# A change to a kernel

A Trainium2 kernel in raw Bass. Each change is traced through the code before it is run; then its result is given, and at the end why.

## The inputs

From the reference program:

~~~python
D_MODEL = 1024
BATCH = 1
SEQ = 256
DEPTH = 1
GRID_W = 64
CTX_LEN = 256
MIX_W = D_MODEL
F_GROUPS = 4
F_DIM = D_MODEL // 8
FOURIER_W = F_GROUPS * F_DIM
GDN_HEADS = 4
GDN_DK = D_MODEL // 8
GDN_DV = D_MODEL // 8
QK_W = GDN_HEADS * GDN_DK
V_W = GDN_HEADS * GDN_DV
IN_W = FOURIER_W + 2 * QK_W + 2 * V_W + 4 * GDN_HEADS
SHORT_CONV = 3
CHUNK = 64
D_FF = ((8 * D_MODEL // 3 + 127) // 128) * 128
EPS = 1e-6
DEPTH_2 = 2
N_MIXERS = 2
N_LAYERS_A = (DEPTH_2 + 1) // 2
N_LAYERS_B = DEPTH_2 // 2
PLE_DIM = 256
CONV_A_WIDTH = 3
D_RNN = D_MODEL
LRU_BLOCK = 256
N_LRU_BLOCKS = D_RNN // LRU_BLOCK
CONV_B_WIDTH = 4
RG_C = 8.0
N_GROUPS = 4
EXPERTS_PER_GROUP = 8
N_EXPERTS = N_GROUPS * EXPERTS_PER_GROUP
TOP_K = 2
D_EXPERT = 512
ROUTE_BLOCK = 128
_drawn_inputs = setup_inputs
def setup_inputs(seed=0):
    out = dict(first_inputs(seed))
    for name, value in second_inputs(seed + 1).items():
        if name != "x":
            out[name + "_2"] = value
    return out
def setup_inputs(seed=0):
    import zlib
    import numpy as np
    out = dict(_drawn_inputs(seed))
    spreads = {}
    factors = {'b_rgate_b_2': 59.177,
     'b_igate_b_2': 31.412,
     'b_router_group_2': 5.198,
     'b_router_expert_2': 4.119,
     'norm_ple_2': 3.757,
     'b_ple_gate_2': 31.043}
    for name, (base, spread) in spreads.items():
        noise = np.random.default_rng([zlib.crc32(name.encode()), seed]).standard_normal(out[name].shape)
        drawn = base * np.exp(spread * noise) if base else spread * noise
        out[name] = __import__('jax').numpy.asarray(drawn.astype(out[name].dtype))
    for name, factor in factors.items():
        out[name] = (out[name] * factor).astype(out[name].dtype)
    return out
~~~

## The kernel

This version passes the check below. Parts that the changes do not touch are left out, as marked.

~~~python
import math
import numpy as np
import concourse.bass as bass
from concourse import mybir
F32 = mybir.dt.float32
F32R = mybir.dt.float32r
I32 = mybir.dt.int32
U32 = mybir.dt.uint32
ALU = mybir.AluOpType
ACT = mybir.ActivationFunctionType
AX = mybir.AxisListType.X
P = 128
D = 1024
KT = D // P
SEQ = 256
NH = SEQ // P
HEADS = 4
# ... lines 18 to 25 left out
E = N_GROUPS * PER_GROUP
LOGITS = 8 + E
DE = 512
SLOTS = 32
TOGETHER = P // SLOTS
QUADS = E // TOGETHER
EXPERT_CHUNKS = 3 * E
# ... lines 33 to 35 left out
LOAD_SLOTS = 4
EXPERT_SLOTS = 10
EXPERT_RINGS = (0, 1, None, None, None, 5, 2, 4, 3, None)
CHUNK = 4096
NEG = -1e30
LN_EXP, SILU, SIGMOID, GELU, EXP, SQRT = (
# ... lines 42 to 45 left out
def layout(items):
    at, out = 0, {}
    for name, n in items:
        out[name] = (at, n)
        at += n
    return out, at
# ... lines 52 to 56 left out
    ("w_router", 2 * KT * LOGITS), ("b_router", 2 * LOGITS),
])
# ... lines 59 to 65 stand in the diff
         ("w_in_b", 2, CHUNK), ("gates", 2, CHUNK), ("w_in_y", 2, CHUNK), ("w_out_b", 2, CHUNK), ("moe1", 0, 0),
         ("ple1", 2, CHUNK)]
N_DENSE = sum(count for _, count, _ in DENSE)
# ... lines 69 to 80 stand in the diff
        return use["ada2b"] + 4
    return use[f"ada{part}"] + i if i < first else use[f"ada{part}b"] + i - first
# ... lines 83 to 85 left out
    quad, at = divmod(q, 3 * TOGETHER)
# ... lines 87 to 100 left out
    first, n, use, at = {}, 0, {}, 0
    for name, count, _ in DENSE:
        first[name] = n
# ... lines 104 to 111 left out
    for part in (1, 2):
        for c in range(4):
            free[first[f"ada{part}"] + c] = ("dense_full", ada_use(use, part, max(0, 2 * c - 1)) + 1)
    for c, last in enumerate((4, 8, 10, 12, 14)):
        free[first["w_in"] + c] = ("dense_full", use["kv"] + last)
    free[first["fourier"]] = ("dense_full", use["dft_y"] + 2)
    for stage, users, per, n_chunks in (("w_out", "w_out", 2, 2), ("w_up", "up", 2, 11), ("w_in_a", "in_a", 2, 6),
                                        ("w_out_a", "out_a", 2, 2), ("w_in_b", "in_b", 2, 2), ("w_out_b", "out_b", 2, 2)):
# ... lines 120 to 140 left out
    for name, count, _ in DENSE:
# ... lines 142 to 184 left out
FIRST, USE, FREE, SLOT, ARRIVAL, LOAD_AFTER, SPLITS, HIGH_SLOT, HIGH_AFTER, LOW_DONE, HALVED = plan()
# ... lines 186 to 192 left out
SEMAPHORES = [
    "param_load", "const_load", "token_load", "mask_load", "sq_added", "out_store",
    "zeroed", "c_cols", "dve_step", "act_step",
# ... lines 196 to 202 stand in the diff
    "o_sq", "o_ss", "o_rstd", "cat_ready", "conv_ready", "ffn_silu", "c_sb",
    "tok_mm", "tok_sb", "gate_ready", "mask_ready", "lg_mm", "route_dve", "route_act", "rank_mm", "route_ready",
# ... lines 205 to 211 left out
def build(nc, t):
    S = {name: nc.alloc_semaphore(name) for name in SEMAPHORES}
# ... lines 214 to 216 left out
        at = nc.sbuf_base - 4 * int(np.prod(shape[1:]))
# ... lines 218 to 222 left out
    bank = [nc.alloc_psum_tensor(f"bank{b}", [P, 512], F32) for b in range(8)]
    hT = nc.alloc_sbuf_tensor("hT", [P, KT, SEQ], F32)
    rates = nc.alloc_sbuf_tensor("rates", [P, 16], F32)
    xn = both_ways("xn", [P, KT, 2, SEQ])
    params = both_ways("params", [P, PARAMS_N])
    consts = nc.alloc_sbuf_tensor("consts", [P, CONSTS_N], F32)
    gains = nc.alloc_sbuf_tensor("gains", [P, 5, KT], F32)
    flag = nc.alloc_sbuf_tensor("flag", [P, 1], I32)
    work = both_ways("work", [P, WORK_N])
    mod = nc.alloc_sbuf_tensor("mod", [P, 48, 2], F32)
    spare = both_ways("spare", [P, CHUNK])
    ring.append(spare)
    def par(name, a=0, size=None):
        at, n = PARAMS[name]
        return params[:, at + a:at + (n if size is None else a + size)]
    def con(name):
        at, n = CONSTS[name]
        return consts[:, at:at + n]
    def wk(name, size=None, off=0):
        at, n = WORK[name]
        return work[:, at + off:at + off + (size or n)]
# ... lines 244 to 246 left out
    ident, ones, strict = con("ident"), con("ones"), con("strict")
    cums = [con("upper"), con("lower")]
    kc = wk("kc").rearrange("p (h s t) -> p h s t", h=HEADS, s=2)
    vc = wk("vc").rearrange("p (h s t) -> p h s t", h=HEADS, s=2)
    qc = wk("qc").rearrange("p (h t) -> p h t", h=HEADS)
    ktok = wk("ktok").rearrange("p (u h d) -> p u h d", u=4, h=HEADS)
    vtok = wk("vtok").rearrange("p (u h d) -> p u h d", u=4, h=HEADS)
    ctxT = wk("ktok").rearrange("p (k t) -> p k t", k=KT)
    zs = wk("zs").rearrange("p (h t) -> p h t", h=HEADS)
    cat = wk("cat").rearrange("p (k t) -> p k t", k=KT)
# ... lines 257 to 263 stand in the diff
    tmat = grouped(ring[LOAD_SLOTS][:])
    blocks, solved, half_u, half_v = (ring[LOAD_SLOTS - 1][:, 1024 * i:1024 * i + 1024] for i in range(4))
    half_u, half_v = grouped(half_u), grouped(half_v)
    side = wk("oT").rearrange("p (u h t) -> p u h t", u=4, h=HEADS)
    p5, p6 = grouped(ring[1][:, 3072:4096]), grouped(ring[2][:, 0:2048])
    vnew = ring[2][:, 2048:3072].rearrange("p (d h t) -> p d h t", d=2, h=HEADS)
    kd, wt = (ring[i][:, 0:3072].rearrange("p (e h t) -> p e h t", e=6, h=HEADS) for i in range(2))
    attnT = wk("dtmp", 2048).rearrange("p (e h t) -> p e h t", e=4, h=HEADS)
    qd = wk("dtmp", 2048, 2048).rearrange("p (e h t) -> p e h t", e=4, h=HEADS)
    xv = [wk("vc").rearrange("p (u h t) -> p u h t", u=4, h=HEADS), vtok]
    egk = [wk("kc").rearrange("p (u h t) -> p u h t", u=4, h=HEADS), ktok]
    outer = wk("masks", 256, 256)
# ... lines 276 to 282 stand in the diff
        return slice(P * (u % 2), P * (u % 2) + P)
    sq2 = wk("dtmp").rearrange("p (k s t) -> p k s t", k=KT, s=2)
# ... lines 285 to 295 left out
    beta = wk("small", 32, 64).rearrange("p (u c) -> p u c", u=4)
    glog = wk("small", 32, 96).rearrange("p (u c) -> p u c", u=4)
# ... lines 298 to 366 left out
    def expert_arrived(eng, layer, q):
        place = q % EXPERT_SLOTS
        r = EXPERT_RINGS[place]
        if r is None:
            before = layer * sum(transfers(x) for x in range(place, EXPERT_CHUNKS, EXPERT_SLOTS))
        else:
            before = ARRIVAL[FIRST[f"moe{layer}"] + r] // 16 - 1
        if q in first_full:
            eng.wait_ge(S[first_full[q]], 16 * (layer + 1))
        eng.wait_ge(S[expert_slots[place][1]], 16 * (before + sum(transfers(x) for x in range(place, q + 1, EXPERT_SLOTS))))
# ... lines 377 to 380 left out
    def arrived(eng, n, half=1):
        if n in HALVED and half == 0:
            eng.wait_ge(S["half_full"], 16 * (HALVED.index(n) + 1))
# ... lines 384 to 389 left out
    def released(eng, n):
        eng.wait_ge(S[f"dense_free{n % BANKS}"], n // BANKS + 1)
# ... lines 392 to 394 left out
    def _(sp):
# ... lines 396 to 402 left out
        seen = 0
# ... lines 404 to 509 left out
    def _(pe):
        mm = nc.tensor.matmul
        count = {}
        def signal(ins, name):
            ins.then_inc(S[name], 1)
            count[name] = count.get(name, 0) + 1
            return count[name]
# ... lines 517 to 533 left out
        def dense_split(use, tiles, x, ready=None, n_k=KT, width=512):
# ... lines 535 to 546 left out
        def first_uses(uses, x, ready, step=None, between=None, together=0):
# ... lines 548 to 572 left out
        def projection(stage, chunk, uses, x, ready, ahead=None, between=None, step=None, together=0):
# ... lines 574 to 593 left out
        for _ in range(3):
# ... lines 595 to 623 left out
        def ada_rows(part, m):
            n = ada_use(USE, part, max(0, 2 * m - 1))
            w = arrived(pe, FIRST[f"ada{part}"] + m)
            if n >= BANKS:
                released(pe, n - BANKS)
            assert signal(rows_of(bank[n % BANKS], w), "dense_full") == n + 1
        def ada_columns(part, m):
            row = late_row if (part, m) == (2, 3) else ada_row[part][:, m % 2]
            released(pe, ada_use(USE, part, max(0, 2 * m - 1)))
            dense(ada_use(USE, part, min(2 * m + 2, 7)), [
                (P * i, P * i + P, [(row[:, P * i:P * i + P], con("sel"))]) for i in range(4)])
        def ada_step(part, m):
            if m < 4:
                ada_rows(part, m)
            if m:
                ada_columns(part, m - 1)
        idle_products(3)
        both = [[x[:, k].rearrange("p s t -> p (s t)") for k in range(KT)] for x in (xh2, xn)]
# ... lines 642 to 696 left out
        def token_major(stage, x, readers={}):
            for u in range(4):
                if u in readers:
                    pe.wait_ge(S[readers[u][0]], readers[u][1])
                s, half = u // 2, u % 2
                n = USE[stage] + u
                released(pe, n - BANKS)
                for h in range(HEADS):
                    last = nc.tensor.transpose(bank[n % BANKS][:, P * h:P * h + P], x[:, h, s, P * half:P * half + P], ident)
                assert signal(last, "dense_full") == n + 1
        for x, name in enumerate(("cos_c", "nsin_c")):
            dense(USE["dft_w"] + x, [(0, 512, [(fo(name), fo("w_f"))])])
        def heads(out, left, right, start=True, stop=True):
# ... lines 710 to 716 stand in the diff
        def key_products(u, b):
            keys = [kc[:, h, u // 2, columns_of(u)] for h in range(HEADS)]
# ... lines 719 to 771 stand in the diff
        for b in range(4):
            released(pe, USE["dft_b"] + b)
# ... lines 774 to 777 left out
        for m in (1, 2):
            ada_step(2, m)
# ... lines 780 to 809 stand in the diff
        for s in range(2):
            pe.wait_ge(S["join_act"], s + 1 + 2)
            pe.wait_ge(S["join_dve"], s + 1 + 2)
            for d in range(2):
                for i, (_, u, h) in enumerate(of_half(s, d)):
                    known = side[first, u, h] if d == 0 else tmat[first, d, u, h, first]
                    last = mm(bank[4 + 2 * s + d][second, 64 * i:64 * i + 64], amat[first, d, u, h, second], known,
                              start=True, stop=True)
                signal(last, "join_mm")
# ... lines 819 to 831 stand in the diff
                pe.wait_ge(S["egk_ready"], EGK_ORDER.index(e) + 1)
# ... lines 833 to 837 left out
        for s in range(2):
            pe.wait_ge(S["join_act"], s + 1 + 6)
# ... lines 840 to 899 left out
        ready = norm_input(late)
# ... lines 901 to 1148 left out
        ready = next_input()
# ... lines 1150 to 1194 left out
    def bc(ap, shape):
        for _ in range(len(shape) - len(ap.shape)):
            ap = ap.unsqueeze(len(ap.shape))
        return ap.to_broadcast(shape)
    @block.scalar
    def _(act):
        count = {}
        def signal(ins, name):
            ins.then_inc(S[name], 1)
            count[name] = count.get(name, 0) + 1
            return count[name]
        def after(ins):
            act.wait_ge(S["act_step"], signal(ins, "act_step"))
# ... lines 1208 to 1239 left out
        def scaled_input(at=None, out=xh):
# ... lines 1241 to 1252 left out
        def functions(name):
            if held.get("set") != name:
                act.preload_act_table_set(name)
            held["set"] = name
# ... lines 1257 to 1265 left out
        signal(act.activation(nlt[1], nlt[1], ACT.Exp, scale=-1.0), "lru_exp")
        act.wait_ge(S["const_load"], 16)
        act.wait_ge(S["token_load"], 32)
        for i in range(4):
            pair = slice(2 * i, 2 * i + 2)
# ... lines 1271 to 1286 left out
        act.dma_start(wk("masks", MASKS_N), t["masks"]).then_inc(S["mask_load"], 16)
        act.wait_ge(S["rate_mm"], 1)
# ... lines 1289 to 1308 left out
        signal(act.activation(gtmp[1], gtmp[1], ACT.Exp, scale=-1.0), "ab_act")
        def to_sbuf(stage, b, out):
            full(USE[stage] + b)
            free(act.activation(out, bank[(USE[stage] + b) % BANKS][:], ACT.Copy), USE[stage] + b)
        for a in range(6):
# ... lines 1314 to 1318 left out
            if a in (0, 1):
                to_sbuf("z", a, wk("zs", 512, 512 * a))
        to_sbuf("u", 1, wk("oT", 512, 512))
        for x in range(2):
# ... lines 1323 to 1343 stand in the diff
                full(n)
                if m >= 2:
# ... lines 1346 to 1375 stand in the diff
            x = bank[2 * s][:].rearrange("p (d u h t) -> p d u h t", d=2, u=2, h=HEADS)
            act.activation(side[high_block, u, :, low], x[high_block, 0], ACT.Identity, scale=-1.0)
            act.activation(tmat[high_block, 1, u, :, low], x[high_block, 1], ACT.Identity, scale=-1.0)
            signal(act.activation(tmat[low, 0, u, :, high_block], x[low, 0], ACT.Identity, scale=-1.0), "join_act")
        low, high_block = slice(0, 64), slice(64, 128)
        for s in range(2):
            act.wait_ge(S["join_mm"], 2 * s + 1 + 8)
# ... lines 1383 to 1385 left out
        for s in range(2):
            act.wait_ge(S["join_mm"], 2 * s + 1 + 12)
# ... lines 1388 to 1443 left out
        for i in range(4):
# ... lines 1445 to 1447 left out
            pair = slice(2 * i, 2 * i + 2)
# ... lines 1449 to 1453 left out
        act.activation(rstd_sq, rstd_sb, ACT.Exp, scale=-1.0)
        signal(act.activation(rstd_sb, rstd_sb, ACT.Exp, scale=-0.5), "rstd_ready")
# ... lines 1456 to 1591 left out
        for half in range(2):
# ... lines 1593 to 1613 left out
            for b in range(2):
                pair = slice(4 * half + 2 * b, 4 * half + 2 * b + 2)
# ... lines 1616 to 1624 left out
    def _(pool):
        pool.memset(flat(19552, KT * 32), 0.0).then_inc(S["zeroed"], 1)
        n_split = [0]
        def split_low(chunks):
            for _ in range(chunks):
                n = SPLITS[n_split[0]]
                for i, (a, b) in enumerate(parts_of(n)):
# ... lines 1632 to 1635 left out
                    pool.tensor_tensor(rv(w), w, rv(high_store[HIGH_SLOT[n]][:, a:b]), ALU.subtract).then_inc(S["w_low"], 1)
# ... lines 1637 to 1639 left out
        pool.memset(solved, 0.0).then_inc(S["tt_zero"], 1)
        pool.memset(ring[LOAD_SLOTS][:], 0.0).then_inc(S["tt_zero"], 1)
        pool.wait_ge(S["mask_load"], 16)
# ... lines 1643 to 1655 stand in the diff
            pool.tensor_tensor(qd[:, e], qd[:, e], qc[:, :, columns_of(u)], ALU.mult).then_inc(S["qd_ready"], 1)
        for u in range(4):
            released(pool, USE["vtok"] + u)
        for d in range(2):
# ... lines 1660 to 1665 stand in the diff
        pool.wait_ge(S["tt_zero"], 3)
# ... lines 1667 to 1676 left out
        pool.wait_ge(S["gc_exp"], 1)
        pool.wait_ge(S["gate_cols"], 3)
        for u in range(4):
            released(pool, USE["ktok"] + u)
        pool.wait_ge(S["dense_full"], ada_use(USE, 2, 1) + 1)
        for e in range(6):
            d, u = e % 2, token_of(e // 2, e % 2)
            pool.tensor_tensor(kd[:, e], ktok[:, u], bc(kdc[:, d, u], shape), ALU.mult).then_inc(S["kd_ready"], 1)
        for e in EGK_ORDER:
            d, u = e % 2, token_of(e // 2, e % 2)
            pool.tensor_tensor(egk[d][:, u], ktok[:, u], bc(begc[:, d, u], shape), ALU.mult).then_inc(S["egk_ready"], 1)
# ... lines 1688 to 1701 left out
    def _(dve):
        v = nc.vector
        count = {}
        def signal(ins, name):
            ins.then_inc(S[name], 1)
            count[name] = count.get(name, 0) + 1
            return count[name]
        def after(ins):
            dve.wait_ge(S["dve_step"], signal(ins, "dve_step"))
# ... lines 1711 to 1716 left out
        def low(x, high, name):
# ... lines 1718 to 1724 left out
        def weights_low(n, halves=(0, 1)):
            for half in halves:
# ... lines 1727 to 1731 left out
                v.tensor_tensor(rv(w), w, rv(high_store[HIGH_SLOT[n]][:, a:b]), ALU.subtract).then_inc(S["w_low_dve"], 1)
# ... lines 1733 to 1746 left out
        def residual(gain, then=None):
            roots()
            for k in range(KT + 1):
# ... lines 1750 to 1752 left out
                    signal(v.scalar_tensor_tensor(tmp[:, k % 4], yT[:, k], gain(k), rstd, ALU.mult, ALU.mult), "dve_step")
                if k:
                    dve.wait_ge(S["dve_step"], count["dve_step"] - (1 if k < KT else 0))
# ... lines 1756 to 1767 left out
        def ada_step(part, m):
            first = USE[f"ada{part}"]
            if m < 4:
                n = first + max(0, 2 * m - 1)
                x = full(n)
                if m >= 2:
                    dve.wait_ge(S["dense_full"], first + 2 * m - 1)
                free(v.tensor_copy(ada_row[part][:, m % 2], x[:]), n)
            if m:
                n = first + min(2 * m, 7)
                x = full(n)[:].rearrange("p (i c) -> p i c", i=4)[:, :, 0:2]
                at = 4 * (4 * part + m - 1)
                free(v.tensor_tensor(mod[:, at:at + 4], x, bc(par("b_ada", at, 4), [P, 4, 2]), ALU.add), n)
# ... lines 1781 to 1864 left out
        for i in range(8):
# ... lines 1866 to 1868 left out
            if i == 7:
                dve.wait_ge(S["rate_mm"], 2)
# ... lines 1871 to 1882 left out
        def square_qk(a):
            dve.wait_ge(S["silu_ready"], 4 if a < 4 else 10)
# ... lines 1885 to 1908 left out
        shape = [P, HEADS, P]
# ... lines 1910 to 1964 stand in the diff
        for j in range(31):
            n, w = 31 - j, j + 1
            x = outer[:, 0:n * w].rearrange("p (r c) -> p r c", r=n)
# ... lines 1968 to 1985 stand in the diff
            dve.wait_ge(S["join_mm"], 2 * s + 2)
            x = bank[5 + 2 * s][fourth].rearrange("p (d u h t) -> p d u h t", d=2, u=2, h=HEADS)
            signal(v.tensor_copy(p5[fourth, :, 2 * s:2 * s + 2], x), "join_dve")
        dve.wait_ge(S["tt_zero"], 3)
        for s in range(2):
            dve.wait_ge(S["join_mm"], 2 * s + 2 + 4)
# ... lines 1992 to 1997 left out
        for s in range(2):
            dve.wait_ge(S["join_mm"], 2 * s + 2 + 8)
            x = bank[5 + 2 * s][high_rows].rearrange("p (u h t) -> p u h t", u=2, h=HEADS)
            signal(v.tensor_copy(p6[high_rows, 1, 2 * s:2 * s + 2], x), "join_dve")
        for s in range(2):
# ... lines 2003 to 2008 stand in the diff
                dve.wait_ge(S["ds_mm"], 2 * n + d + 1)
# ... lines 2010 to 2017 left out
        dve.wait_ge(S["silu_ready"], 11)
# ... lines 2019 to 2077 left out
        for j in range(KT):
# ... lines 2079 to 2085 left out
            if j % 2:
                n = USE["in_a"] + 3 * (j // 2) + 2
                x = full(n)
                pair = slice((j - 1) % 4, (j - 1) % 4 + 2)
# ... lines 2090 to 2099 left out
        def add_output(stage, layer):
            for b in range(4):
                n = USE[stage] + b
                x = full(n)
                pair = slice(2 * b, 2 * b + 2)
# ... lines 2105 to 2109 left out
        def moe(layer):
# ... lines 2111 to 2115 left out
            bias = par("b_router", LOGITS * layer, LOGITS)
# ... lines 2117 to 2138 left out
            pair = [P, 2, NH, E]
# ... lines 2140 to 2330 left out
        def scans(j):
# ... lines 2332 to 2334 left out
            dve.wait_ge(S["dve_step"], count["dve_step"])
# ... lines 2336 to 2371 left out
def columns(v):
    v = v.reshape(-1, P)
    return np.ascontiguousarray(v.T)
def constants():
# ... lines 2376 to 2379 left out
    parts = {
        "ident": np.eye(P), "upper": np.triu(np.ones((P, P))), "lower": np.tril(np.ones((P, P))),
        "strict": np.triu(np.ones((P, P)), 1), "ones": np.ones((P, P)), "sel": sel,
        "iota": np.broadcast_to(np.arange(SLOTS), (P, SLOTS)),
# ... lines 2384 to 2391 stand in the diff
    dft = {"cos_c": np.cos(c), "nsin_c": -np.sin(c), "cos_l": tiles(np.cos(l) * norm), "sin_l": tiles(np.sin(l) * norm)}
    return consts, masks, {k: v.reshape(P, -1).astype(np.float32) for k, v in dft.items()}
_ORDER = ["x", "ctx", "p", "params", "consts", "masks", "dense", "w_gate", "w_up", "w_down"]
def kernel(**inputs):
# ... lines 2396 to 2398 left out
    consts, masks, dft = constants()
    each = lambda v: np.broadcast_to(v.reshape(1, -1), (P, v.size))
    w_in, conv = a["w_in"][0], a["w_qkv_conv"][0]
    both = np.stack([a["c"][0], a["c_ctx"]], 1)
# ... lines 2403 to 2453 left out
~~~

## The check

Each version is built for the chip and then run in the instruction-level simulator with its race detector on. The run must end, and the outputs must be finite and agree with the reference within bounds. A version can fail by a data race, a semaphore race, a deadlock, NaN or inf, wrong values, a read of memory that it has not written, or a refusal by the build. The simulator fills memory that was never written with NaN and refuses most reads of bytes that still belong to an earlier tile.

## Change 1, to the kernel above

~~~diff
--- before.py
+++ after.py
@@ -59,7 +59,7 @@
 CONSTS, CONSTS_N = layout([
     ("ident", P), ("upper", P), ("lower", P), ("strict", P), ("ones", P), ("sel", P), ("iota", SLOTS), ("iota1", SLOTS), ("eps", 1),
 ])
-MASKS, MASKS_N = layout([("neg", 2 * P)])
+MASKS, MASKS_N = layout([("keep", 2 * P)])
 FOURIER, FOURIER_N = layout([("cos_c", P), ("nsin_c", P), ("w_f", 4 * P), ("cos_l", 2 * SEQ), ("sin_l", 2 * SEQ)])
 DENSE = [("ada0", 4, CHUNK), ("w_in", 5, CHUNK), ("fourier", 1, FOURIER_N), ("ada1", 4, CHUNK), ("ada2", 4, CHUNK), ("w_out", 2, CHUNK), ("w_up", 11, CHUNK),
          ("w_down", 8, FT * P), ("w_in_a", 6, CHUNK), ("w_out_a", 2, CHUNK), ("moe0", 0, 0), ("ple0", 2, CHUNK),
@@ -69,12 +69,12 @@
 SPLIT = ("w_in", "w_out", "w_up", "w_down", "w_in_a", "w_out_a", "ple0", "w_in_b", "w_in_y", "ple1")
 EARLY_ADA, LATE_ADA = (2, 0), (3, 1)
 SPARE_RING = RING
-USES = [("ada0", 4), ("kv", 8), ("q", 2), ("z", 2), ("u", 2), ("dft_w", 2), ("vtok", 4), ("ktok", 4), ("ada1", 3), ("dft_b", 4),
-        ("ada1b", 5), ("ada2", 1), ("dft_y", 2), ("ada2b", 5),
+USES = [("ada0", 4), ("kv", 8), ("q", 2), ("z", 2), ("u", 2), ("dft_w", 2), ("ada1", 2), ("vtok", 4), ("ktok", 4), ("dft_b", 4),
+        ("ada1b", 6), ("ada2", 1), ("dft_y", 2), ("ada2b", 5),
         ("w_out", 4), ("ada2c", 2), ("up", FT), ("down", 4), ("in_a", 12), ("out_a", 4), ("ple0", 4), ("in_b", 4), ("gates0", 8), ("in_y0", 2), ("gates1", 8), ("in_y1", 2),
         ("out_b", 4), ("ple1", 5)]
 def ada_use(use, part, i):
-    first = (None, 3, 1)[part]
+    first = (None, 2, 1)[part]
     if part == 2 and i in (5, 7):
         return use["ada2c"] + i // 7
     if part == 2 and i == 6:
@@ -196,7 +196,7 @@
     "sq_ready", "ss_ready", "rstd_ready", "xn_scaled", "xn_ready", "h_ready", "dense_full",
     "rate_mm", "ab_sb", "ab_act", "ab_dve", "silu_ready",
     "qk_sq", "qk_ss", "qk_rstd", "qk_norm",
-    "gate_cols", "gc_exp", "kk_mm", "g_rows", "b_rows", "g_diff", "g_masked", "decay", "qd_exp", "att_exp",
+    "gate_cols", "gc_exp", "kk_mm", "g_rows", "b_rows", "rows_sb", "g_diff_dve", "packed", "packed_pool", "decay", "qd_exp", "att_exp", "att_masked", "qk_sb",
     "at_ready", "qk_mm", "att_ready", "solved", "tt_zero", "diag_act", "diag_pool", "scaled_v", "qd_ready",
     "kd_ready", "egk_ready",
     "join_mm", "join_act", "join_dve", "w_mm", "w_sb", "vn_mm", "vn_sb", "o_mm", "ds_mm", "s_ready",
@@ -257,7 +257,7 @@
     uT = wk("oT").rearrange("p (g t) -> p g t", g=4)
     state = wk("S").rearrange("p (d h e) -> p d h e", d=2, h=HEADS)
     oT = wk("oT").rearrange("p (h t) -> p h t", h=HEADS)
-    neg = wk("masks", 2 * P).rearrange("p (d t) -> p d t", d=2)
+    keep = wk("masks", 2 * P).rearrange("p (d t) -> p d t", d=2)
     def grouped(ap, t=P):
         return ap.rearrange("p (d u h t) -> p d u h t", d=2, u=4, h=HEADS) if t else ap.rearrange("p (d u h) -> p d u h", d=2, u=4)
     amat = grouped(xn[:].rearrange("p k s t -> p (k s t)"))
@@ -276,7 +276,12 @@
     gcs, gexps = wk("masks", 96, 512), wk("masks", 96, 608)
     gcol, gtot, gdiff = (grouped(wk("masks", 32, 512 + 32 * i), 0) for i in range(3))
     egcol, egl, kdc = (grouped(wk("masks", 32, 608 + 32 * i), 0) for i in range(3))
-    begc = grouped(wk("masks", 32, 704), 0)
+    begc = gneg = grouped(wk("masks", 32, 704), 0)
+    rows_sb = wk("S", 3 * P, 512).rearrange("p (x t) -> p x t", x=3)
+    qk_sb = wk("kc", 1024).rearrange("p (u h t) -> p u h t", u=2, h=HEADS)
+    packed = half_v
+    BY_DVE = (1, 3)
+    row_bank, key_bank, beta_bank = (0, 1, 3, 6, 0, 1, 7, 4), (4, 5, 3, 6), (2, 7, 2, 5)
     def token_of(n, d):
         return 2 * (n // 2) + (n % 2 if d == 0 else 1 - n % 2)
     def columns_of(u):
@@ -710,7 +715,7 @@
             for h in range(HEADS):
                 last = mm(out[:, P * h:P * h + P], left(h), right(h), start=start, stop=stop)
             return last
-        for n in (USE["u"], USE["u"] + 1):
+        for n in (USE["u"], USE["u"] + 1, USE["dft_w"], USE["dft_w"] + 1):
             released(pe, n)
         pe.wait_ge(S["gate_cols"], 1)
         pe.wait_ge(S["qk_norm"], 6)
@@ -719,53 +724,62 @@
             signal(heads(bank[b], lambda h: keys[h], lambda h: keys[h]), "kk_mm")
         def query_products(u, b):
             signal(heads(bank[b], lambda h: kc[:, h, 1, columns_of(u)], lambda h: qc[:, h, columns_of(u)]), "qk_mm")
-        def decay_rows(e):
-            d, u = e % 2, token_of(e // 2, e % 2)
-            b = bank[(0, 1, 2, 3, 6, 7, 0, 1)[e]]
-            signal(heads(b, lambda h: glog[:, u, 4 * d + h:4 * d + h + 1].to_broadcast([P, P]), lambda h: cums[d]), "g_rows")
-        def beta_rows(e):
-            u = token_of(e // 2, 0)
-            pe.wait_ge(S["g_diff"], e + 1)
-            if e >= 4:
-                pe.wait_ge(S["qd_exp"], e - 3)
-            b = bank[(0, 1, 2, 3, 6, 7, 0, 1)[e]]
-            signal(heads(b, lambda h: beta[:, u, h:h + 1].to_broadcast([P, P]), lambda h: ident), "b_rows")
+        def spread(b, group, x, r, h):
+            part = slice(32 * group, 32 * group + 32)
+            one = ident[part, 32 * group + r + h:32 * group + r + h + 1].to_broadcast([32, P])
+            return mm(bank[b][:, P * h:P * h + P], one, rows_sb[part, x], start=True, stop=True)
+        def decay_rows(n):
+            for h in range(HEADS):
+                for d in range(2):
+                    last = spread(row_bank[2 * n + d], d, d, 8 * token_of(n, d) + 4 * d, h)
+                    if h == HEADS - 1:
+                        signal(last, "g_rows")
+        def beta_rows(u):
+            for h in range(HEADS):
+                last = spread(beta_bank[u], 2, 2, 8 * u, h)
+            signal(last, "b_rows")
+        rates = glog.rearrange("p u c -> p (u c)")
+        for i, m in enumerate((cums[0], cums[1], ones)):
+            last = mm(bank[6][:, 32 * i:32 * i + 32], m, rates, start=True, stop=True)
+        signal(last, "rate_mm")
+        for x, (m, columns) in enumerate(((cums[0], glog), (cums[1], glog), (ident, beta))):
+            for h in range(HEADS):
+                last = mm(bank[7][32 * h:32 * h + 32, P * x:P * x + P], columns.rearrange("p u c -> p (u c)"), m, start=True, stop=True)
+        signal(last, "rate_mm")
         key_products(0, 4)
         key_products(1, 5)
-        for n in (USE["dft_w"], USE["dft_w"] + 1):
-            released(pe, n)
-        rates = glog.rearrange("p u c -> p (u c)")
-        for i, m in enumerate((cums[0], cums[1], ones)):
-            last = mm(bank[7][:, 32 * i:32 * i + 32], m, rates, start=True, stop=True)
-        signal(last, "rate_mm")
+        pe.wait_ge(S["rows_sb"], 1)
         decay_rows(0)
-        for e in (1, 2, 3):
-            decay_rows(e)
         beta_rows(0)
-        decay_rows(4)
         pe.wait_ge(S["gate_cols"], 2)
-        decay_rows(5)
+        decay_rows(1)
+        beta_rows(1)
+        pe.wait_ge(S["decay"], 2)
+        decay_rows(2)
+        pe.wait_ge(S["decay"], 3)
+        key_products(2, 3)
+        pe.wait_ge(S["decay"], 4)
+        key_products(3, 6)
+        pe.wait_ge(S["at_ready"], 2)
         beta_rows(2)
-        pe.wait_ge(S["at_ready"], 1)
-        decay_rows(6)
-        pe.wait_ge(S["at_ready"], 2)
-        decay_rows(7)
         pe.wait_ge(S["at_ready"], 3)
-        key_products(2, 2)
-        beta_rows(4)
+        beta_rows(3)
         pe.wait_ge(S["at_ready"], 4)
-        key_products(3, 3)
-        beta_rows(6)
-        query_products(2, 4)
+        decay_rows(3)
+        pe.wait_ge(S["att_exp"], 1)
+        ada_rows(1, 0)
+        pe.wait_ge(S["att_exp"], 2)
+        ada_rows(1, 1)
+        token_major("vtok", vc, {0: ("at_ready", 6), 1: ("at_ready", 7)})
+        token_major("ktok", kc)
+        query_products(2, 6)
+        pe.wait_ge(S["at_ready"], 8)
         query_products(3, 5)
-        token_major("vtok", vc, {0: ("at_ready", 7), 1: ("qd_exp", 4), 2: ("at_ready", 8)})
-        token_major("ktok", kc)
-        for m in range(2):
-            ada_step(1, m)
         for x in range(2):
             for u in range(NH):
                 dense(USE["dft_b"] + 2 * x + u, [
                     (P * g, P * g + P, [(uT[:, g, P * u:P * u + P], fo_w[:, x, P * g:P * g + P])]) for g in range(4)])
+        ada_columns(1, 0)
         for m in range(2, 5):
             ada_step(1, m)
         ada_step(2, 0)
@@ -780,30 +794,36 @@
         ada_columns(2, 2)
         def of_half(s, d=None):
             return [(i, u, h) for i in ((0, 1) if d is None else (d,)) for u in (2 * s, 2 * s + 1) for h in range(HEADS)]
-        pe.wait_ge(S["solved"], 2)
+        def quarters(pair):
+            return slice(64 * pair, 64 * pair + 32), slice(64 * pair + 32, 64 * pair + 64)
+        pe.wait_ge(S["solved"], 1)
         pe.wait_ge(S["att_ready"], 4)
         for b in range(2):
             released(pe, USE["dft_y"] + b)
         for s in range(2):
-            for pair in range(2):
-                first, second = slice(64 * pair, 64 * pair + 32), slice(64 * pair + 32, 64 * pair + 64)
-                for i, (d, u, h) in enumerate(of_half(s)):
+            for i, (d, u, h) in enumerate(of_half(s)):
+                for pair in range(2):
+                    first, second = quarters(pair)
                     last = mm(bank[4 + 2 * s + pair][second, 32 * i:32 * i + 32], amat[first, d, u, h, second],
                               half_v[first, d, u, h], start=True, stop=True)
-                signal(last, "join_mm")
+                    if i == 15:
+                        signal(last, "join_mm")
+        pe.wait_ge(S["solved"], 2)
         for n in (2, 3, 4, 6):
             released(pe, ada_use(USE, 2, n))
         for s in range(2):
             for pair in range(2):
                 pe.wait_ge(S[("join_act", "join_dve")[pair]], s + 1)
-                first, second = slice(64 * pair, 64 * pair + 32), slice(64 * pair + 32, 64 * pair + 64)
-                for i, (d, u, h) in enumerate(of_half(s)):
+            for i, (d, u, h) in enumerate(of_half(s)):
+                for pair in range(2):
+                    first, second = quarters(pair)
                     out = bank[2 * s + pair][:, 32 * i:32 * i + 32]
                     if pair == 1 or d == 0:
                         last = mm(out[first], p5[second, d, u, h], half_u[second, d, u, h], start=True, stop=True)
                     if pair == 0 or d == 1:
                         last = mm(out[second], half_u[second, d, u, h], p5[second, d, u, h], start=True, stop=True)
-                signal(last, "join_mm")
+                    if i == 15:
+                        signal(last, "join_mm")
         first, second = slice(0, 64), slice(64, 128)
         pe.wait_ge(S["diag_act"], 1)
         pe.wait_ge(S["diag_pool"], 1)
@@ -819,13 +839,15 @@
         for s in range(2):
             for d in range(2):
                 pe.wait_ge(S[("join_act", "join_dve")[d]], s + 1 + 4)
-                for i, (_, u, h) in enumerate(of_half(s, d)):
+            for i, (_, u, h) in enumerate(of_half(s, 0)):
+                for d in range(2):
                     out = bank[2 * s + d][:, 64 * i:64 * i + 64]
                     if d == 0:
                         last = mm(out[first], p6[second, d, u, h], tmat[second, d, u, h, second], start=True, stop=True)
                     else:
                         last = mm(out[second], side[second, u, h], p6[second, d, u, h], start=True, stop=True)
-                signal(last, "join_mm")
+                    if i == 7:
+                        signal(last, "join_mm")
         def key_weights(n):
             for d in range(2):
                 e, u = 2 * n + d, token_of(n, d)
@@ -1323,21 +1345,33 @@
             to_sbuf("dft_w", x, fo_w[:, x])
         def by_head(b):
             return b[:].rearrange("p (h t) -> p h t", h=HEADS)
-        act.wait_ge(S["gate_cols"], 2)
-        signal(act.activation(gexps, gcs, ACT.Exp), "gc_exp")
-        for e in range(8):
+        act.wait_ge(S["rate_mm"], 4)
+        signal(act.activation(rows_sb, bank[7][:, 0:3 * P].rearrange("p (x t) -> p x t", x=3), ACT.Copy), "rows_sb")
+        def exponent(out, e, sign, d, u):
+            for h in range(HEADS):
+                last = act.activation(out[:, h], bank[row_bank[e]][:, P * h:P * h + P], ACT.Relu,
+                                      bias=(gneg, gcol)[sign < 0][:, d, u, h:h + 1], scale=sign)
+            return last
+        def decayed(e):
             d, u = e % 2, token_of(e // 2, e % 2)
-            if e >= 4:
-                act.wait_ge(S["g_diff"], e + 1)
-                signal(act.activation(qd[:, e - 4], by_head(bank[(6, 7, 0, 1)[e - 4]]), ACT.Exp), "qd_exp")
-            act.wait_ge(S["g_masked"], e + 1)
-            if e >= 4:
-                att = attnT[:, e - 4]
-                signal(act.activation(att, amat[:, d, u] if d == 0 else att, ACT.Exp), "att_exp")
-            signal(act.activation(amat[:, d, u], amat[:, d, u], ACT.Exp, scale=1.0 - 2.0 * d), "decay")
-        for stage, tile in (("vtok", "vtok"), ("ktok", "ktok")):
-            for u in range(4):
-                to_sbuf(stage, u, wk(tile, 512, 512 * u))
+            if e in BY_DVE:
+                act.wait_ge(S["g_diff_dve"], BY_DVE.index(e) + 1)
+            else:
+                act.wait_ge(S["g_rows"], e + 1)
+                after(exponent(amat[:, d, u], e, 2.0 * d - 1.0, d, u))
+            signal(act.activation(amat[:, d, u], amat[:, d, u], ACT.Exp, scale=-1.0), "decay")
+        def attention_decay(e):
+            att = attnT[:, e - 4]
+            after(exponent(att, e, -1.0, e % 2, token_of(e // 2, e % 2)))
+            signal(act.activation(att, att, ACT.Exp, scale=-1.0), "att_exp")
+        def query_decay(e):
+            signal(act.activation(qd[:, e - 4], by_head(bank[row_bank[e]]), ACT.Exp), "qd_exp")
+        def pack(us, ready):
+            act.wait_ge(S["at_ready"], ready)
+            for q in range(2):
+                part = slice(32 * q, 32 * q + 32)
+                last = act.activation(packed[part, :, us], amat[part, :, us, :, part], ACT.Copy)
+            signal(last, "packed")
         def ada_rows(part, ms):
             for m in ms:
                 n = ada_use(USE, part, max(0, 2 * m - 1))
@@ -1346,30 +1380,51 @@
                     full(ada_use(USE, part, 2 * m - 2))
                 row = late_row if (part, m) == (2, 3) else ada_row[part][:, m % 2]
                 free(act.activation(row, bank[n % BANKS][:], ACT.Copy), n)
-        ada_rows(1, (0, 1))
+        act.wait_ge(S["gate_cols"], 2)
+        for e in range(6):
+            decayed(e)
+            if e >= 4:
+                query_decay(e)
+                attention_decay(e)
+        decayed(6)
+        decayed(7)
+        ada_rows(1, (0,))
+        pack(slice(2, 4), 8)
+        query_decay(6)
+        attention_decay(6)
+        query_decay(7)
+        attention_decay(7)
+        signal(act.activation(gexps, gcs, ACT.Exp), "gc_exp")
+        ada_rows(1, (1,))
+        for stage, tile in (("vtok", "vtok"), ("ktok", "ktok")):
+            for u in range(4):
+                to_sbuf(stage, u, wk(tile, 512, 512 * u))
+        act.wait_ge(S["qk_mm"], 2)
+        for u in range(2):
+            signal(act.activation(qk_sb[:, u], by_head(bank[(6, 5)[u]]), ACT.Copy), "qk_sb")
         for x in range(4):
             to_sbuf("dft_b", x, fo_b[:, x // 2, x % 2].rearrange("p g e -> p (g e)"))
         ada_rows(1, (2, 3))
+        functions(SILU)
+        signal(act.activation(wk("zs"), wk("zs"), ACT.Silu), "silu_ready")
+        functions(LN_EXP)
         ada_rows(2, (0,))
         for b in range(2):
             to_sbuf("dft_y", b, wk("cat", 512, 512 * b))
         ada_rows(2, (1, 2))
-        functions(SILU)
-        signal(act.activation(wk("zs"), wk("zs"), ACT.Silu), "silu_ready")
-        functions(LN_EXP)
+        low, high_block = slice(0, 32), slice(32, 64)
+        for s in range(2):
+            act.wait_ge(S["join_mm"], 2 * s + 1)
+            x = bank[4 + 2 * s][high_block].rearrange("p (d u h t) -> p d u h t", d=2, u=2, h=HEADS)
+            signal(act.activation(p5[high_block, :, 2 * s:2 * s + 2], x, ACT.Copy), "join_act")
         act.wait_ge(S["tt_zero"], 2)
         act.wait_ge(S["tt_zero"], 3)
-        act.wait_ge(S["solved"], 2)
+        act.wait_ge(S["solved"], 1)
         for q in range(2):
             part = slice(32 * q, 32 * q + 32)
             act.activation(side[part, :, :, part], half_v[part, 0], ACT.Copy)
             last = act.activation(tmat[part, 1, :, :, part], half_v[part, 1], ACT.Copy)
         signal(last, "diag_act")
-        low, high_block = slice(0, 32), slice(32, 64)
-        for s in range(2):
-            act.wait_ge(S["join_mm"], 2 * s + 1)
-            x = bank[4 + 2 * s][high_block].rearrange("p (d u h t) -> p d u h t", d=2, u=2, h=HEADS)
-            signal(act.activation(p5[high_block, :, 2 * s:2 * s + 2], x, ACT.Copy), "join_act")
         for s in range(2):
             act.wait_ge(S["join_mm"], 2 * s + 1 + 4)
             u = slice(2 * s, 2 * s + 2)
@@ -1643,13 +1698,19 @@
         shape = [P, HEADS, P]
         def heads(m):
             return m.unsqueeze(1).to_broadcast(shape)
-        for e in range(8):
-            d, u = e % 2, token_of(e // 2, e % 2)
-            pool.wait_ge(S["g_diff"], e + 1)
-            x = amat[:, d, u]
-            if e in (5, 7):
-                pool.tensor_tensor(attnT[:, e - 4], x, heads(neg[:, 1]), ALU.add)
-            pool.tensor_tensor(x, x, heads(neg[:, 0]), (ALU.add, ALU.subtract)[d]).then_inc(S["g_masked"], 1)
+        def pack(us, ready, quarters):
+            pool.wait_ge(S["at_ready"], ready)
+            for q in quarters:
+                part = slice(32 * q, 32 * q + 32)
+                last = pool.tensor_copy(packed[part, :, us], amat[part, :, us, :, part])
+            last.then_inc(S["packed_pool"], 1)
+        pool.wait_ge(S["tt_zero"], 2)
+        pack(slice(0, 2), 4, range(4))
+        pack(slice(2, 4), 8, (2,))
+        pool.wait_ge(S["packed_pool"], 2)
+        for e in range(4):
+            pool.wait_ge(S["att_exp"], e + 1)
+            pool.tensor_tensor(attnT[:, e], attnT[:, e], heads(keep[:, e % 2]), ALU.mult).then_inc(S["att_masked"], 1)
         for e in range(4):
             u = token_of(2 + e // 2, e % 2)
             pool.wait_ge(S["qd_exp"], e + 1)
@@ -1660,6 +1721,11 @@
             for u in range(4):
                 pool.tensor_tensor(xv[d][:, u], vtok[:, u], bc(beta[:, u, 4 * d:4 * d + 4], shape), ALU.mult)\
                     .then_inc(S["scaled_v"], 1)
+        for e in range(4):
+            u = token_of(2 + e // 2, e % 2)
+            pool.wait_ge(S["qk_sb"], u - 1)
+            pool.wait_ge(S["att_masked"], e + 1)
+            pool.tensor_tensor(attnT[:, e], attnT[:, e], qk_sb[:, u - 2], ALU.mult).then_inc(S["att_ready"], 1)
         pool.wait_ge(S["dense_full"], USE["dft_b"] + 4)
         pool.memset(wk("oT"), 0.0).then_inc(S["tt_zero"], 1)
         pool.wait_ge(S["solved"], 2)
@@ -1910,55 +1976,49 @@
         def by_head(b):
             return b[:].rearrange("p (h t) -> p h t", h=HEADS)
         dve.wait_ge(S["rate_mm"], 3)
-        both_rates = [bank[7][:, 32 * i:32 * i + 32].rearrange("p (u d h) -> p d u h", u=4, d=2) for i in range(3)]
+        both_rates = [bank[6][:, 32 * i:32 * i + 32].rearrange("p (u d h) -> p d u h", u=4, d=2) for i in range(3)]
         for d in range(2):
             v.tensor_copy(gcol[:, d], both_rates[d][:, d])
+            v.tensor_scalar(gneg[:, d], both_rates[d][:, d], -1.0, None, ALU.mult)
         after(v.tensor_copy(gtot, both_rates[2]))
         signal(v.tensor_tensor(gdiff, gtot, gcol, ALU.subtract), "gate_cols")
         dve.wait_ge(S["gate_cols"], 2)
-        row_bank, key_bank = (0, 1, 2, 3, 6, 7, 0, 1), (4, 5, 2, 3)
-        def difference(e):
-            d, u = e % 2, token_of(e // 2, e % 2)
-            dve.wait_ge(S["g_rows"], e + 1)
-            signal(v.tensor_tensor(amat[:, d, u], by_head(bank[row_bank[e]]), bc(gcol[:, d, u], shape), ALU.subtract), "g_diff")
-        def key_matrix(e):
+        def by_keys(e):
             d, u = e % 2, token_of(e // 2, e % 2)
             dve.wait_ge(S["decay"], e + 1)
             dve.wait_ge(S["kk_mm"], u + 1)
-            x, keys = amat[:, d, u], by_head(bank[key_bank[u]])
-            if d == 0:
-                after(v.tensor_tensor(x, keys, x, ALU.mult))
-                dve.wait_ge(S["b_rows"], e // 2 + 1)
-                signal(v.tensor_tensor(x, x, by_head(bank[row_bank[e]]), ALU.mult), "at_ready")
-            else:
-                for h in range(HEADS):
-                    last = v.scalar_tensor_tensor(x[:, h], keys[:, h], beta[:, u, 4 + h:5 + h], x[:, h], ALU.mult, ALU.mult)
-                signal(last, "at_ready")
-        for e in range(3):
-            difference(e)
-        for e in range(8):
-            key_matrix(e)
-            if e + 3 < 8:
-                difference(e + 3)
-        dve.wait_ge(S["gc_exp"], 1)
-        signal(v.tensor_tensor(begc, beta.rearrange("p u (d h) -> p d u h", d=2), egcol, ALU.mult), "gate_cols")
+            return u, amat[:, d, u], by_head(bank[key_bank[u]])
+        def exponent(e):
+            d, u = e % 2, token_of(e // 2, e % 2)
+            dve.wait_ge(S["g_rows"], e + 1)
+            for h in range(HEADS):
+                last = v.tensor_scalar(amat[:, d, u, h], bank[row_bank[e]][:, P * h:P * h + P], gcol[:, d, u, h:h + 1], 0.0,
+                                       ALU.subtract, ALU.max)
+            signal(last, "g_diff_dve")
+        exponent(1)
+        for e in range(0, 8, 2):
+            if e == 2:
+                exponent(3)
+            u, x, keys = by_keys(e)
+            before = signal(v.tensor_tensor(x, keys, x, ALU.mult), "dve_step")
+            u1, x1, keys1 = by_keys(e + 1)
+            for h in range(HEADS):
+                last = v.scalar_tensor_tensor(x1[:, h], keys1[:, h], beta[:, u1, 4 + h:5 + h], x1[:, h], ALU.mult, ALU.mult)
+            signal(last, "at_ready")
+            dve.wait_ge(S["dve_step"], before)
+            dve.wait_ge(S["b_rows"], u + 1)
+            signal(v.tensor_tensor(x, x, by_head(bank[beta_bank[u]]), ALU.mult), "at_ready")
         def columns_added(part, m):
             n = ada_use(USE, part, min(2 * m, 7))
             x = full(n)[:].rearrange("p (i c) -> p i c", i=4)[:, :, 0:2]
             at = 4 * (4 * part + m - 1)
             free(v.tensor_tensor(mod[:, at:at + 4], x, bc(par("b_ada", at, 4), [P, 4, 2]), ALU.add), n)
         dve.wait_ge(S["at_ready"], 8)
-        flat_amat = xn[:].rearrange("p k s t -> p (k s t)").rearrange("p (g t) -> p t g", t=P)
-        for q in range(4):
-            part = slice(32 * q, 32 * q + 32)
-            last = v.transpose(blocks[part].rearrange("p (r c) -> p c r", r=32), flat_amat[part, part])
-        after(last)
-        columns_added(1, 1)
-        for e in range(4):
-            d, u = e % 2, token_of(2 + e // 2, e % 2)
-            dve.wait_ge(S["qk_mm"], u - 1)
-            dve.wait_ge(S["att_exp"], e + 1)
-            signal(v.tensor_tensor(attnT[:, e], by_head(bank[2 + u]), attnT[:, e], ALU.mult), "att_ready")
+        last_quarter = slice(96, 128)
+        after(v.tensor_copy(packed[last_quarter, :, 2:4], amat[last_quarter, :, 2:4, :, last_quarter]))
+        dve.wait_ge(S["packed"], 1)
+        dve.wait_ge(S["packed_pool"], 2)
+        after(v.transpose(blocks.rearrange("p (r c) -> p c r", r=32), packed.rearrange("p d u h c -> p c (d u h)")))
         keys, inverse = (x.rearrange("p (r c) -> p r c", r=32) for x in (blocks, solved))
         dve.wait_ge(S["tt_zero"], 1)
         after(v.memset(solved[:, 0:1024:33], 1.0))
@@ -1968,18 +2028,15 @@
             after(v.tensor_tensor(x, keys[:, j, w:].unsqueeze(2).to_broadcast([P, n, w]),
                                   inverse[:, j, 0:w].unsqueeze(1).to_broadcast([P, n, w]), ALU.mult))
             after(v.tensor_tensor(inverse[:, w:, 0:w], inverse[:, w:, 0:w], x, ALU.subtract))
-            if j in (9, 14, 18):
-                columns_added(1, (9, 14, 18).index(j) + 2)
-            if j == 28:
-                columns_added(2, 1)
+            if j in (11, 14, 17, 20):
+                columns_added(1, (11, 14, 17, 20).index(j) + 1)
+            if j == 24:
+                dve.wait_ge(S["gc_exp"], 1)
+                signal(v.tensor_tensor(begc, beta.rearrange("p u (d h) -> p d u h", d=2), egcol, ALU.mult), "gate_cols")
+        signal(v.transpose(half_v.rearrange("p d u h c -> p c (d u h)"), inverse.rearrange("p r c -> p c r")), "solved")
         signal(v.transpose(half_u.rearrange("p d u h c -> p c (d u h)"), inverse), "solved")
-        signal(v.transpose(half_v.rearrange("p d u h c -> p c (d u h)"), inverse.rearrange("p r c -> p c r")), "solved")
-        for m in range(2, 4):
+        for m in range(1, 4):
             columns_added(2, m)
-        for n in (2, 4, 6):
-            released(dve, ada_use(USE, 2, n))
-        v.scalar_tensor_tensor(gains[:, 2], mod[:, 32:40, 0], 1.0, par("g_pre_ffn"), ALU.add, ALU.mult)
-        after(v.tensor_tensor(gains[:, 3], mod[:, 16:24, 0], par("g_post_mix"), ALU.mult))
         dve.wait_ge(S["tt_zero"], 2)
         third, fourth = slice(64, 96), slice(96, 128)
         for s in range(2):
@@ -2003,6 +2060,10 @@
             dve.wait_ge(S["join_mm"], 2 * s + 2 + 12)
             x = bank[1 + 2 * s][high_rows].rearrange("p (u h t) -> p u h t", u=2, h=HEADS)
             signal(v.tensor_scalar(tmat[high_rows, 1, 2 * s:2 * s + 2, :, low_rows], x, -1.0, None, ALU.mult), "join_dve")
+        for n in (2, 4, 6):
+            released(dve, ada_use(USE, 2, n))
+        v.scalar_tensor_tensor(gains[:, 2], mod[:, 32:40, 0], 1.0, par("g_pre_ffn"), ALU.add, ALU.mult)
+        after(v.tensor_tensor(gains[:, 3], mod[:, 16:24, 0], par("g_post_mix"), ALU.mult))
         for n in range(3):
             for d in range(2):
                 u, x = token_of(n, d), by_head(bank[2 + d])
@@ -2384,8 +2445,8 @@
         "iota1": np.broadcast_to(np.arange(1, SLOTS + 1), (P, SLOTS)), "eps": np.full((P, 1), EPS),
     }
     consts = np.concatenate([parts[n].reshape(P, -1) for n in CONSTS], 1).astype(np.float32)
-    neg = np.stack([np.where(i[None, :] >= i[:, None], 0.0, NEG), np.where(i[None, :] <= i[:, None], 0.0, NEG)], 1)
-    masks = neg.reshape(P, -1).astype(np.float32)
+    keep = np.stack([i[None, :] >= i[:, None], i[None, :] <= i[:, None]], 1)
+    masks = keep.reshape(P, -1).astype(np.float32)
     c = 2 * np.pi * np.outer(i, i) / P
     l = 2 * np.pi * np.outer(np.arange(SEQ), np.arange(SEQ)) / SEQ
     norm = 1.0 / math.sqrt(P * SEQ)
~~~

### Trace

1. The hunks, in order.
   - MASKS goes from additive `neg` to 0/1 `keep`.
   - USES moves `ada1` (2 uses) ahead of `vtok`, `ada1b` becomes 6, and `first` becomes 2.
   - Semaphores: `g_diff` and `g_masked` go; `rows_sb`, `g_diff_dve`, `packed`, `packed_pool`, `att_masked` and `qk_sb` come.
   - New views: `gneg` (= `begc`), `rows_sb` in S, `qk_sb` in kc, `packed` = `half_v`, and new bank tables.
   - PE: rows are made by selection, with a new order; `ada_rows(1, …)` goes early; the join loops are interleaved and `solved` is split.
   - ACT: exponents by Relu, packing, and a new order. Pool: masking, packing and `att_ready`. DVE: pairs of keys, one transpose, moved gains.

2. Use numbers. ada0 0-3, kv 4-11, q 12-13, z 14-15, u 16-17, dft_w 18-19, ada1 20-21, vtok 22-25, ktok 26-29, dft_b 30-33, ada1b 34-39, ada2 40, dft_y 41-42, ada2b 43-47. The total is unchanged (3+5 = 2+6). PE issues 20, 21, vtok, ktok, dft_b, then `ada_columns(1, 0)` at 34, rows 35, columns 36, rows 37, columns 38 and 39. Each `assert signal(...) == n + 1` agrees.

3. BANKS is left out. The old readers (`vtok` 20 waits at_ready 7 for bank 0, 21 waits qd_exp 4 for bank 1, 22 waits for key banks 2 and 3) fit four dense banks, 0-3. On that reading ada1 falls on banks 0 and 1, and vtok on 2, 3, 0, 1.

4. Row values. PE puts 32 columns of `glog` or `beta` at each quadrant 32h of bank 7, three blocks of 128 columns. All 128 partitions are written before ACT copies them on `rate_mm` 4. `spread` picks row 8u+4d+h through an ident column in row group d or 2. For e=5: u=token_of(2,1)=3, row 28+h, which is glog[u=3, c=4+h]. For beta the row is 8u+h. Operand start partitions are 0, 32 and 64, all legal. Each bank takes one row group at a time, so no two row tiles meet in a bank; alternating d changes the bank.

5. Are the S columns 512-895 free? S has 1024 columns (2·4·128), so it fits. Earlier users of S are not printed. State is written after `ds_mm`, behind every spread on PE.

6. Decay algebra. For d=0, ACT forms Relu(gcol−row) with bias `gcol`, then exp(−x) = exp(min(row−gcol, 0)). For d=1, bias `gneg` and scale +1 give exp(min(gcol−row, 0)); DVE's `subtract, max` matches. On the kept side t≥p the old value was already ≤ 0, so it is equal. The other side is now about 1 where it was 0. Is it read? `keys[:, j, w:]` takes only columns past j, and the joins take `amat[first, …, second]`, above the diagonal. The printed readers never use it.

7. Attention: sign −1 gives exp(min(row−gcol, 0)), and `keep[:, e % 2]` selects t≥p or t≤p as the old masks did. For d=1 the suffix sums make t≤p non-positive. The unmasked side is finite, so times 0 gives 0.

8. Bank reuse, one place at a time.
   - Bank 6: rates are read by DVE; decay_rows(1) waits gate_cols 2, raised after the reads.
   - Bank 7: rows are read by ACT; beta_rows(1) comes after `rows_sb`. It is read at e=2; decay_rows(3) waits at_ready 4.
   - Banks 0 and 1: decay_rows(2) waits `decay` 2, and e=1 reaches it through `g_diff_dve`.
   - Banks 3 and 6: key_products wait decay 3 and 4.
   - Bank 2: beta_rows(2) waits at_ready 2, the e=0 product.
   - Bank 5: keys u=1 are read by e=1 and e=2. The signal order is e=1, e=0, e=3, e=2, and at_ready 3 is e=3, queued behind e=2's key read on DVE's strict FIFO.
   - Bank 4: keys u=0 are read by e=0 and e=3; at_ready 4 covers both.

9. The next reuse. Bank 0's last row reader is attention_decay(4), guarded by att_exp 1; bank 1 by att_exp 2. vtok0 on bank 2 waits at_ready 6 (e=4's beta). vtok1 on bank 3 waits at_ready 7, raised by e=7, which reads u=2 keys. query_products(2,6): u=3 keys are last read at e=6's first op, before at_ready 7. query_products(3,5) waits at_ready 8. Bank work of z and q lies behind the dft_w releases on ACT, or is unchanged.

10. Deadlock over the loop. DVE first needs g_rows 2, kk 1 and 2, b_rows 1: all issued before PE waits decay 2. exponent(3) needs g_rows 4, available once gate_cols is 2. Then decay 4 leads to keys u=2 and 3, at_ready 4 to decay_rows(3), and ACT's decayed(6) gets g_rows 7. att_exp 1 precedes decayed(6) on ACT. vtok 24 needs use 20 freed; ACT frees it before pack. Pool's last att_ready waits `qk_sb`, behind the ktok copies on ACT, which need only PE. No cycle appears.

11. Later chain: 38 needs 34 freed (DVE j=11), ada2 40 needs 36 (j=14), 42 needs 38 (j=17), 43 needs 39 (j=20). All precede `solved`. 44 is freed only after `solved` 2, and PE asks for it only after waiting `solved` 2; 47 needs 43, freed by ACT. It closes.

12. Packing. at_ready 4 means e=0..3, that is u 0 and 1 in both d: Pool's four quarters. For u 2-3, ACT does quarters 0 and 1, Pool 2, DVE 3, all after at_ready 8. DVE's transpose waits `packed` 1, `packed_pool` 2 and its own copy. `half_v` is [P,2,4,4,32], so shapes match. Pool's ring-slot waits before its memset are not printed; that memset already writes the same ring tile.

13. `qk_sb` overwrites kc after qk_mm 2, behind every kc read on PE; `egk[0]` is written on Pool after the Pool reads, behind Pool's wait on `tt_zero` 3, raised by the memset that follows those reads. Does `begc` overwrite `gneg` while ACT still uses it as bias? DVE waits `gc_exp` 1, which ACT raises after attention_decay(7). Closed.

14. Joins. At i=15 pair 0 signals, then pair 1, keeping the order 2s+1, 2s+2. The pairs write different banks. Stage 1 reads `half_v`, now the first `solved`. Banks 4-7 were last read by ACT, covered by att_ready 4 through att_masked and qk_sb. ACT's p5 copies before tt_zero touch ring[1], not the zeroed regions. diag_act needs only `half_v`.

15. Weighing: no certain fault was found. The riskiest new access is the unmasked half of `amat`, closed by `keys[:, j, w:]`; next is bank 5 for beta_rows(3), closed by at_ready 3 behind e=2's key read. What remains is the unseen earlier use of S and the ring waits. The forecast is a pass.

Verdict before the run: it passes the check (chance of passing: 82 in 100).

### Result

The version passed the check.

## Why change 1 passed

A near version failed with a data race:

~~~text
RaceCondition: Serialization hazard (Pool instruction with Q7 core 2 writing SBUF partitions 32-47 then Pool instruction with Q7 core 0 writing SBUF partitions 32-47): the earlier instruction is Pool instruction #12 and engine Pool is only synchronized with Pool instructions through #10 when the current instruction issues; two Q7 cores both reading, or both writing, the same 16 SBUF partitions at the same time can corrupt data and hang the Pool engine (seen on trn2 hardware). Make the Pool engine wait for the earlier instruction's completion before it issues the current one.
Earlier instruction:
[cut]
~~~

From that version to this one:

~~~diff
--- before.py
+++ after.py
@@ -197,5 +197,5 @@
     "rate_mm", "ab_sb", "ab_act", "ab_dve", "silu_ready",
     "qk_sq", "qk_ss", "qk_rstd", "qk_norm",
-    "gate_cols", "gc_exp", "kk_mm", "g_rows", "b_rows", "rows_sb", "g_diff_dve", "packed", "decay", "qd_exp", "att_exp", "att_masked", "qk_sb",
+    "gate_cols", "gc_exp", "kk_mm", "g_rows", "b_rows", "rows_sb", "g_diff_dve", "packed", "packed_pool", "decay", "qd_exp", "att_exp", "att_masked", "qk_sb",
     "at_ready", "qk_mm", "att_ready", "solved", "tt_zero", "diag_act", "diag_pool", "scaled_v", "qd_ready",
     "kd_ready", "egk_ready",
@@ -1704,7 +1704,9 @@
                 part = slice(32 * q, 32 * q + 32)
                 last = pool.tensor_copy(packed[part, :, us], amat[part, :, us, :, part])
-            last.then_inc(S["packed"], 1)
+            last.then_inc(S["packed_pool"], 1)
+        pool.wait_ge(S["tt_zero"], 2)
         pack(slice(0, 2), 4, range(4))
         pack(slice(2, 4), 8, (2,))
+        pool.wait_ge(S["packed_pool"], 2)
         for e in range(4):
             pool.wait_ge(S["att_exp"], e + 1)
@@ -2015,5 +2017,6 @@
         last_quarter = slice(96, 128)
         after(v.tensor_copy(packed[last_quarter, :, 2:4], amat[last_quarter, :, 2:4, :, last_quarter]))
-        dve.wait_ge(S["packed"], 3)
+        dve.wait_ge(S["packed"], 1)
+        dve.wait_ge(S["packed_pool"], 2)
         after(v.transpose(blocks.rearrange("p (r c) -> p c r", r=32), packed.rearrange("p d u h c -> p c (d u h)")))
         keys, inverse = (x.rearrange("p (r c) -> p r c", r=32) for x in (blocks, solved))
~~~

The place most easily broken is Pool's move from whole-tile instructions to quarter-tile ones. Pool's `pool.memset(solved, 0.0)` and `pool.memset(ring[LOAD_SLOTS][:], 0.0)` start at partition 0, so core 2 writes partitions 32-47. In `pack`, `part = slice(32, 64)` at q=1 starts at 32, so core 0 writes 32-47.

The message gives the rule: two cores must not both write, or both read, the same 16 partitions at once. It shows core 2, then core 0, writing 32-47, with Pool instruction #12 not yet waited for. Among the printed Pool lines, that fits a memset followed by q=1 of `pack`; #12 is likely the second memset, as the message text shown does not name it.

The added `pool.wait_ge(S["tt_zero"], 2)` makes Pool wait for both memsets. Neither `mask_load` nor `at_ready` 4 implies their completion in the printed lines.

The opposite crossing follows: `pack` ends at q=2, where cores 0 and 1 work on 64-95, and the whole-tile `attnT` multiply gives those to cores 4 and 5. `pool.wait_ge(S["packed_pool"], 2)` precedes it; that crossing alone was not run. The separate name lets Pool count only its own increments, since ACT also raises `packed`. DVE then waits `packed` 1 and `packed_pool` 2, the same three increments as before.

On a chip. No chip run of this version is shown, and a pass in the simulator leaves that open.

The trace in hindsight. Step 12 came nearest: it counts the quarters and the waits `packed` 1 and `packed_pool` 2, but only towards DVE's transpose. It does not ask which Q7 core serves each partition, and no step quotes `pool.wait_ge(S["tt_zero"], 2)` or Pool's own wait on `packed_pool`. So the pass was forecast without closing the risk that the near version exposed.

Steps 6, 8 and 9 hold on recount and carry the rest.

Step 3 infers four dense banks with `BANKS` left out, and step 9 builds on it. Step 5 leaves earlier uses of S open, and step 12 leaves the ring-slot waits open. The pass shows no race there in the simulator.

To carry over. When a change adds Pool instructions on operands starting at partition 32, 64 or 96 among ones starting at 0, count the Q7 cores from each start partition.
